# A change to a kernel

A Trainium2 kernel in raw Bass. Each change is traced through the code before it is run; then its result is given, and at the end why.

## The inputs

From the reference program:

~~~python
D_MODEL = 1024
BATCH = 1
SEQ = 512
DEPTH = 2
HEAD_DIM = 64
EPS = 1e-6
LRU_WIDTH = D_MODEL // 2
LRU_BLOCKS = 8
LRU_BLOCK = LRU_WIDTH // LRU_BLOCKS
LRU_CONV = 4
LRU_C = 8.0
SB_HEADS = 8
SB_WIDTH = SB_HEADS * HEAD_DIM
Q_BLOCK = 128
N_EVEN_SPLITS = 5
SWA_HEADS = D_MODEL // HEAD_DIM
SWA_KV_HEADS = 4
SWA_GROUP = SWA_HEADS // SWA_KV_HEADS
WINDOW = 128
D_FF = 2816
FFN_CONV = 3
N_EVEN = (DEPTH + 1) // 2
N_ODD = DEPTH // 2
N_A_LAYERS = DEPTH // 2
N_B_LAYERS = DEPTH - N_A_LAYERS
DIFF_HEADS = D_MODEL // (2 * HEAD_DIM)
DIL_GROUPS = ((128, 1), (512, 4), (2048, 16))
N_GROUPS = len(DIL_GROUPS)
DIL_HEADS = D_MODEL // HEAD_DIM
D_FF_2 = 4 * D_MODEL
ROPE_THETA = 10000.0
BLOCK = 128
LAM_STD = 0.1
_drawn_inputs = setup_inputs
def setup_inputs(seed=0):
    out = dict(first_inputs(seed))
    for name, value in second_inputs(seed + 1).items():
        if name != "x":
            out[name + "_2"] = value
    return out
def setup_inputs(seed=0):
    import zlib
    import numpy as np
    out = dict(_drawn_inputs(seed))
    spreads = {}
    factors = {'norm_mix_g': 6.274,
     'norm_ffn_g': 5.214,
     'ev_ba': 8.0,
     'ev_bx': 8.0,
     'ev_qn_g': 8.0,
     'ev_kn_g': 8.0,
     'od_qn_g': 8.0,
     'od_kn_g': 8.0,
     'od_sinks': 4.042,
     'ffn_conv_b': 6.882,
     'a_norm_2': 2.862,
     'a_q_gain_2': 5.462,
     'a_k_gain_2': 5.428,
     'a_lam_q1_2': 5.415,
     'a_lam_k1_2': 4.597,
     'a_sub_gain_2': 4.603,
     'kv_norm_2': 8.0,
     'kv_k_gain_2': 8.0,
     'b_norm_2': 8.0,
     'b_q_gain_2': 8.0,
     'm_norm_2': 2.729,
     'a_lam_q2_2': 3.791,
     'a_lam_k2_2': 2.979}
    for name, (base, spread) in spreads.items():
        noise = np.random.default_rng([zlib.crc32(name.encode()), seed]).standard_normal(out[name].shape)
        drawn = base * np.exp(spread * noise) if base else spread * noise
        out[name] = __import__('jax').numpy.asarray(drawn.astype(out[name].dtype))
    for name, factor in factors.items():
        out[name] = (out[name] * factor).astype(out[name].dtype)
    return out
~~~

## The kernel

This version passes the check below. Parts that the changes do not touch are left out, as marked.

~~~python
from contextlib import ExitStack
import math
import numpy as np
import concourse.bass as bass
from concourse import mybir
F32 = mybir.dt.float32
F32R = mybir.dt.float32r
BF16 = mybir.dt.bfloat16
ALU = mybir.AluOpType
ACT = mybir.ActivationFunctionType
AX = mybir.AxisListType
P = 128
S = 512
D = 1024
DC = D // P
DH = 64
NB = S // P
# ... lines 18 to 26 left out
GROUPS = 3
# ... lines 28 to 31 left out
def constants():
# ... lines 33 to 52 left out
    square = np.concatenate([
        np.eye(P, dtype=np.float32), np.ones((P, P), np.float32), heads, rot,
# ... lines 55 to 59 left out
        self.rows, self.at = 0, {}
    def add(self, name, n):
        self.at[name] = self.rows
# ... lines 63 to 77 left out
class Stage:
    unit = 0
    seen = {}
    def __init__(self, kind, n, kc, weights, rhs, gain=0, dest=0, rope=False, perm=0, gate=None, source="", layer=0, first=0):
        self.kind, self.n, self.kc, self.weights, self.rhs = kind, n, kc, weights, rhs
        self.gain, self.dest, self.rope, self.perm, self.gate = gain, dest, rope, perm, gate
# ... lines 84 to 89 stand in the diff
        self.kbase = Stage.seen.get(kind, 0)
        Stage.seen[kind] = self.kbase + n
# ... lines 92 to 94 left out
def program(nc, a, out):
    Stage.unit, Stage.seen = 0, {}
    ctx = ExitStack()
    def sb(name, shape, dt=F32, where=ctx):
        return where.enter_context(nc.sbuf_tensor(name, shape, dt))
    def sem(name):
        return ctx.enter_context(nc.semaphore(name))
    def past(n):
        return n + CR
    with ctx:
# ... lines 105 to 117 left out
        sb("to_512", [P, 8])
        raw = [sb(f"w_raw{j}", [P, DC * P]) for j in range(2)]
        whi = [sb(f"w_hi{j}", [P, DC * P], F32R) for j in range(2)]
        wlo = [sb(f"w_lo{j}", [P, DC * P], F32R) for j in range(2)]
        xT = sb("xT", [P, DC * S])
        yhi = sb("y_hi", [P, DC * S], F32R)
        y1 = ExitStack()
        with y1:
# ... lines 126 to 134 stand in the diff
        def masks_to(end, n):
            return maskb[:, (end - n) * P:end * P]
        def col(name, k=0, n=1):
            at = PT.at[name]
            return PV[:, at + k:at + k + n] if isinstance(k, int) else PV[:, bass.ds(k + at, n)]
        def gain(k):
            return PV[:, PT.at["gains"] + k:PT.at["gains"] + k + 1]
        u1 = ExitStack()
        with u1:
            hhi = sb("h_hi", [P, DC * S], F32R, u1)
# ... lines 145 to 154 stand in the diff
        sb("h_space", [P, 2 * DC * S])
        TMP = sb("tmp", [P, 8 * S])
        tmp = [TMP[:, j * S:(j + 1) * S] for j in range(8)]
        z1 = ExitStack()
        with z1:
            Z = sb("Z", [P, 36 * S], F32, z1)
        z2 = ExitStack()
        with z2:
            mhi = sb("mid_hi", [P, DC * S], F32R, z2)
            mlo = sb("mid_lo", [P, DC * S], F32R, z2)
        sb("z_space", [P, 36 * S])
        PS = ctx.enter_context(nc.psum_tensor("banks", [P, 8 * S], F32))
        bank = [PS[:, j * S:(j + 1) * S] for j in range(8)]
# ... lines 168 to 173 stand in the diff
        s_whi, s_wlo = sem("w_hi_ready"), sem("w_lo_ready")
        gemm = sem("gemm_done")
        evac = [sem("evac0"), sem("evac1")]
        bar_pe, bar_act, bar_dve = sem("bar_pe"), sem("bar_act"), sem("bar_dve")
        s_const, s_masks, s_gates, s_x, s_ini, s_out = (sem(n) for n in ("consts", "masks", "gates", "x_in", "silu_c", "out_done"))
        s_par = [sem(f"par{t}") for t in range(PT_TILES + 1)]
        s_pt, s_ptc, s_zero, s_zgate = sem("par_t"), sem("par_c"), sem("zeroed"), sem("gates_zeroed")
        s_adaw = [sem(f"ada_w{j}") for j in range(4)]
        s_c, s_ct = sem("c_in"), sem("c_t")
        s_first, s_acc, s_red = sem("ada_first"), sem("ada_sums"), sem("ada_reduced")
        s_xt, s_xc = sem("x_t"), sem("x_c")
        n_sq, n_add, n_ss, n_ln, n_rstd, n_t, n_hi, n_lod, n_lop = (
            sem("n_" + n) for n in ("sq", "add", "ss", "ln", "rstd", "t", "hi", "lo_dve", "lo_pool"))
        h_sq, h_ss, h_ln, h_rstd, h_qn, h_rot, h_a, h_b, h_out = (
            sem("h_" + n) for n in ("sq", "ss", "ln", "rstd", "qn", "rot", "a", "b", "out"))
        v_tp, v_out = sem("v_tp"), sem("v_out")
        cv = sem("conv_step")
        f_cv, f_silu, f_hi, f_lo = (sem("f_" + n) for n in ("conv", "silu", "hi", "lo"))
        r_r, r_hi, r_lo = (sem("r_" + n) for n in ("relu", "hi", "lo"))
        l_g, l_a, l_d, l_y = sem("l_gate"), sem("l_act"), sem("l_dve"), sem("l_yhi")
        dv, av = sem("dve_chain"), sem("act_chain")
        squares = tmp[5:7]
# ... lines 196 to 202 left out
        steps = []
        def gemm_stage(kind, n, kc, w, rhs, k0=0, first=0, gain=0, dest=0, rope=False, perm=0, gate=None, source=""):
# ... lines 205 to 259 left out
        steps += [("bar", None), ("attn", dict(mode="diff", base=0)), ("bar", None)]
        gemm_stage("down", 8, DC, a["a_w_o_2"][0], "y", gate=None)
        mlp(0)
        for half in range(2):
# ... lines 264 to 269 stand in the diff
            for g in range(GROUPS):
                gemm_stage("head", 4, DC, a["b_w_q_2"][0], "h", first=g * D + half * 512, gain=G_B + g, dest=4 * g, rope=True)
            steps += [("bar", None), ("attn", dict(mode="dil", base=4 * half))]
        steps.append(("bar", None))
        gemm_stage("down", 8, DC, a["b_w_o_2"][0], "y", gate=None)
        mlp(1)
        steps.append(("bar", None))
        stages = [st for k, st in steps if k == "gemm"]
# ... lines 278 to 280 left out
        at = {}
        for mode in ("swa", "diff", "dil"):
            at[mode] = {e: sem(f"{mode}_{e}") for e in
                        ("high_parts", "low_parts", "values_in", "block_scores", "reduced", "neg_max", "diagonal", "scores", "probs", "values_added", "inverted", "output", "output_high", "output_low", "max_spread", "sink_or_denominator", "squares_or_taken", "mean_square", "log_mean", "rms_scale", "difference", "normed")}
        stk = {e: sem(f"stick_{e}") for e in ("high_parts", "low_parts", "values_in", "scores", "abs", "exp", "log", "softplus", "suffix_sums", "weights", "values_added", "output_high", "output_low")}
        lam_rows = [tmp[4][:, k * 256:(k + 1) * 256] for k in range(2)]
        def par_rows():
            src = {"a_sub_gain": a["a_sub_gain_2"], "ev_conv_w": a["ev_conv_w"][0].rearrange("j n -> (j n)"),
# ... lines 289 to 325 left out
        def ada_load(sp, part, i):
            q = ada_parts[part]
            if i >= 4:
                sp.wait_ge(s_acc, past(q["before"] + i - 3))
            n = 2 + (q["before"] + i) // 4
            assert (q["before"] + i) % 4 == i % 4 and n > 0
            sp.dma_start(q["ring"][i % 4], ada_source(q["blocks"][i // DC], i % DC)).then_inc(s_adaw[i % 4], 16)
# ... lines 333 to 343 left out
        def ffn_ada(st, l):
            if st.kind != "ffn" or st.layer:
                return range(0)
# ... lines 347 to 353 stand in the diff
            return ([], list(range(DC))) if shifted[ni] else (list(range(0, DC, 2)), list(range(1, DC, 2)))
        def low_done(ni, c):
            eng = 0 if c in lows_of(ni)[0] else 1
            before = sum(len(lows_of(n)[eng]) for n in range(ni))
            return (n_lop, n_lod)[eng], before + lows_of(ni)[eng].index(c) + 1
        def norm_low(eng, done, ni, c, shift):
            eng.wait_ge(n_hi, past(DC * ni + c + 1))
            if shift:
                eng.scalar_tensor_tensor(ch(hlo, c), tmp[c], shift(c), ch(hhi, c), ALU.add, ALU.subtract).then_inc(done, 1)
            else:
                eng.tensor_tensor(ch(hlo, c), tmp[c], ch(hhi, c), ALU.subtract).then_inc(done, 1)
# ... lines 365 to 427 left out
        KDUP = 14
        ST = bank[3:5]
        VW = 3 * DH
        def room(mode):
            if mode == "dil":
                return TMP[:, 0:12 * VW], [TMP[:, 12 * VW + j * S:12 * VW + (j + 1) * S] for j in range(2)], TMP[:, 12 * VW + 2 * S:12 * VW + 3 * S]
            return zt(24, 2) if mode == "diff" else Z[:, 24 * S:24 * S + NB * VW], [zt(26 + j) for j in range(4)], zt(30)
        block = ctx.enter_context(nc.Block())
# ... lines 436 to 442 stand in the diff
                if k >= 4:
                    sp.wait_ge(s_first, 2 * (k - 3))
                sp.dma_start(ring_first[k % 4], ada_source(0, k, FIRST)).then_inc(s_adaw[k % 4], 16)
            sp.dma_start(Z[:, 0:N_MASK * P], a["masks"]).then_inc(s_masks, 16)
            sp.wait_ge(s_zgate, 1)
            for w, name in enumerate(("ev_wa", "ev_wx")):
                for b in range(2):
                    tiles = Z[64 * b:64 * b + 64, 32 * S:34 * S].rearrange("p (t w n) -> p t w n", w=2, n=P)
                    sp.dma_start(tiles[:, :, w, 64 * b:64 * b + 64],
                                 a[name][0].rearrange("(t b) k j -> b k t j", b=2)[b]).then_inc(s_gates, 16)
            def load(st, i, j):
                u = st.base + j + 2 * i
                half = st.base // 2 + i
                sp.wait_ge(s_wlo, past(u - 1))
# ... lines 457 to 466 stand in the diff
                    for i in range(4 * DC):
                        ada_load(sp, 0, i)
                if len(ffn_ada(st, 0)):
                    for l in range(st.n):
                        load(st, l // 2, l % 2)
                        for i in ffn_ada(st, l):
                            ada_load(sp, 1, i)
# ... lines 474 to 482 left out
            for t in range(NB):
                for hh in range(2):
                    sp.wait_ge(s_xc, DC + 2 * t + hh + 1)
                    sp.dma_start(out[0, t * P:(t + 1) * P, hh * S:(hh + 1) * S], zt(2 * t + hh)).then_inc(s_out, 16)
            sp.wait_ge(s_out, 16 * 2 * NB)
        @block.gpsimd
        def _(pool):
            starts(pool, [s_wlo, n_lop])
            for c in range(DC):
                pool.wait_ge(n_sq, past(c + 1))
                pool.wait_ge(n_add, past(1 + c))
                pool.tensor_tensor(sq_sum, sq_sum, squares[c % 2], ALU.add).then_inc(n_add, 1)
            def split(st, i, j):
                u = st.base + j + 2 * i
# ... lines 497 to 503 stand in the diff
                    for c in lows_of(ni)[0]:
# ... lines 505 to 507 left out
                split_before = steps[at_step - 1][0] == "norm"
# ... lines 509 to 530 left out
        @block.tensor
        def _(pe):
# ... lines 533 to 539 stand in the diff
                pe.drain().then_inc(bar_pe, 1)
                pe.wait_ge(bar_act, nbar[0])
                pe.wait_ge(bar_dve, nbar[0])
# ... lines 543 to 547 left out
            def post(st, l, par, u, half):
# ... lines 549 to 559 left out
                def vpost(part):
                    if part == "a":
                        pe.wait_ge(evac[par], past(half + 1))
# ... lines 563 to 568 left out
            def gemm_units(st):
                hi, lo = {"h": (hhi, hlo), "y": (yhi, ylo), "mid": (mhi, mlo)}[st.rhs]
                def do(this, before):
                    l, par, u, half = this
# ... lines 573 to 575 left out
                    pe.wait_ge(evac[par], past(half))
# ... lines 577 to 600 left out
            def ready(st, first, part, k):
                if not first:
                    return
                high = part == "hi"
# ... lines 605 to 610 left out
                elif st.source == "f":
                    pe.wait_ge(f_hi if high else f_lo, past(mid_base["f"] + k + 1))
                elif st.source == "r":
                    pe.wait_ge(r_hi if high else r_lo, past(mid_base["r"] + k + 1))
# ... lines 615 to 621 left out
            pe.wait_ge(s_const, 16)
# ... lines 623 to 649 left out
            def lru():
                pe.wait_ge(s_gates, 64)
                for t in range(LC):
                    for w in range(2):
                        wt = Z[:, 32 * S + (2 * t + w) * P:32 * S + (2 * t + w + 1) * P]
                        mm = pe.matmul(bank[4 * w + t], wt, zt(t), start=True, stop=True)
# ... lines 656 to 664 stand in the diff
                    for kt in chunks:
# ... lines 666 to 674 stand in the diff
                        pe.matmul(z, kl, qh, start=False, stop=True).then_inc(e["scores"], 1)
                def suffix_sums(i, par):
                    h = 2 * i + par
                    pe.wait_ge(e["softplus"], past(4 * h + NB))
                    for kt in range(NB - 1, -1, -1):
                        n = S - kt * P
                        z = stick_z(par, kt)
                        for k2 in range(NB - 1, kt, -1):
                            o = (k2 - kt) * P
                            pe.matmul(z[:, o:n], nones, zt(16 + k2)[:, 0:S - k2 * P], start=False, stop=False, skip_group_check=True)
                        pe.matmul(z, ntri, zt(16 + kt)[:, 0:n], start=False, stop=True, skip_group_check=True).then_inc(e["suffix_sums"], 1)
                def values(i, par):
                    h = 2 * i + par
                    pe.wait_ge(e["values_in"], past(i + 1))
                    for kt in range(NB - 1, -1, -1):
                        n = S - kt * P
                        pe.wait_ge(e["weights"], past(4 * h + NB - kt))
# ... lines 692 to 704 left out
            def attn(mode, base):
                e, lay, ql, fl = at[mode], layout(mode), quad_list(mode), fills(mode)
# ... lines 707 to 719 stand in the diff
                        after = [i for i in range(nf) if fl[i][0] == bk]
                        pe.wait_ge(e["reduced"], past(nf * hh + before[-1] + 1 if before else nf * (hh - 1) + after[-1] + 1))
                        if mode == "diff" and bk == 1:
                            pe.wait_ge(e["log_mean"], past(pp - 2 + par))
                        if par == 0:
# ... lines 725 to 733 stand in the diff
                                    pe.matmul(m[:, c0:c0 + n - P], q, k[:, 0:n - P], start=True, stop=True)
                                pe.matmul(m[:, c0 + n - P:c0 + n], identb[:, :], mask(M_C), start=True, stop=False)
                                mm = pe.matmul(m[:, c0 + n - P:c0 + n], q, k[:, n - P:n], start=False, stop=True)
                                continue
                            if g == 0:
                                pe.matmul(m[:, c0:c0 + n], identb[:, :], masks_to((M_C1 if mode == "swa" else M_C) + 1, n // P), start=True, stop=False)
# ... lines 740 to 743 left out
                            mm = pe.matmul(m[:, c0:c0 + n], q, k, start=False, stop=True)
                        mm.then_inc(e["block_scores"], 1)
# ... lines 746 to 754 stand in the diff
                    pe.wait_ge(e["probs"], past(nq * hh + q - 1))
                    for c0, n, c, first, masks in regions:
# ... lines 757 to 764 stand in the diff
                        for off, m in masks:
                            pe.matmul(t[:, c0 + off:c0 + off + P], identb[:, :], mask(m), start=False, stop=False, skip_group_check=True)
                        mm = pe.matmul(o, onesr[:, :], qv(diag[:, :], par * S), start=False, stop=True)
                    mm.then_inc(e["scores"], 1)
                def values(head, q):
# ... lines 770 to 773 left out
                    if q == 0:
                        pe.wait_ge(e["values_in"], past(head[0] + 1 if mode == "swa" else pp + 1 if mode == "diff" else 2 * pp + 2))
                        pe.wait_ge(e["squares_or_taken" if mode == "dil" else "output"], past(hh - 3 if mode == "swa" and par == 0 else hh - 1))
# ... lines 777 to 851 left out
        def _(act):
# ... lines 853 to 861 left out
            def bar():
# ... lines 863 to 889 left out
            def high(kc, par, u, half):
# ... lines 891 to 893 left out
            def post(st, l, par, u, half):
# ... lines 895 to 928 left out
                def down():
                    if st.squares is not None:
                        act.wait_ge(evac[par], past(half + 1))
                        act.wait_ge(n_add, past((DC + 1) * st.squares + l))
                        act.activation(squares[par], ch(xT, l), ACT.Square).then_inc(n_sq, 1)
                return {"head": head, "v": v, "gelu": gelu, "ffn": ffn, "relu": relu, "down": down}.get(st.kind, lambda: None)
            def gemm_units(st):
                def do(this, before):
                    l, par, u, half = this
                    last = isinstance(l, int) and l == st.n - 1
# ... lines 939 to 947 left out
            def norm(ni, si, scale, shift, fresh):
                if fresh:
                    act.wait_ge(n_ss, past(si))
                    act.activation(squares[0], bank[2], ACT.Ln, bias=eps, scale=1.0 / D).then_inc(n_ln, 1)
                    act.wait_ge(n_ln, past(si))
                    act.activation(rstd[:, :], squares[0], ACT.Exp, scale=-0.5).then_inc(n_rstd, 1)
                for c in range(DC):
                    act.wait_ge(n_t, past(DC * ni + c + 1))
                    if shift:
                        act.activation(ch(hhi, c), tmp[c], ACT.Identity, bias=shift(c)).then_inc(n_hi, 1)
                    else:
                        act.activation(ch(hhi, c), tmp[c], ACT.Copy).then_inc(n_hi, 1)
            def lru():
# ... lines 961 to 973 left out
                for t in range(LC):
                    act.wait_ge(l_d, 3 * LC + 3 * t + 3)
# ... lines 976 to 985 stand in the diff
                        n = S - kt * P
                        c = 4 * h + STICK_ORDER.index(kt) + 1
                        act.wait_ge(e["scores"], past(c))
                        act.wait_ge(e["exp"], past(c - 1))
                        act.activation(zt(13)[:, 0:n], stick_z(par, kt), ACT.Abs).then_inc(e["abs"], 1)
# ... lines 991 to 995 left out
                        act.activation(zt(20 + kt)[:, 0:n], zt(14)[:, 0:n], ACT.Ln, bias=1.0).then_inc(e["log"], 1)
                def weights(i, par):
                    h = 2 * i + par
                    act.wait_ge(e["values_added"], past(h))
                    for kt in range(NB - 1, -1, -1):
                        act.wait_ge(e["suffix_sums"], past(4 * h + NB - kt))
                        act.activation(zt(9 + kt)[:, 0:S - kt * P], stick_z(par, kt), ACT.Exp).then_inc(e["weights"], 1)
                def y_high(i, par):
                    r = slice(64 * par, 64 * par + 64)
                    act.wait_ge(e["values_added"], past(2 * i + par + 1))
                    act.activation(ch(yhi, i + 4)[r, :], stick_out(par), ACT.Copy).then_inc(e["output_high"], 1)
# ... lines 1007 to 1021 left out
            def attn(mode, base):
                e, lay, ql = at[mode], layout(mode), quad_list(mode)
                nq, ng = len(ql), lay["ng"]
# ... lines 1025 to 1030 stand in the diff
                        act.wait_ge(e["scores"], past(nq * 2 * (pp - 1)))
# ... lines 1032 to 1040 stand in the diff
                def take_output(head):
                    j, s, par = head
                    pp = base + j
                    act.wait_ge(e["values_added"], past(nq * (2 * pp + par + 1)))
                    act.wait_ge(e["inverted"], past(pp))
                    act.activation(extra[64 * par:64 * par + 64, :], bank[5 + par][64 - 64 * par:128 - 64 * par, :], ACT.Copy).then_inc(e["sink_or_denominator"], 1)
                    act.wait_ge(e["output_low"], past(pp))
                    act.activation(ytile[64 * par:64 * par + 64, :], bank[5 + par][64 * par:64 * par + 64, :], ACT.Copy).then_inc(e["squares_or_taken"], 1)
                def second_values(j):
                    pp = base + j
                    act.wait_ge(e["values_added"], past(nq * 2 * pp))
                    for g in range(ng):
                        src = zt(24 + 4 * g + j).rearrange("p (c d) -> p c d", d=P)[:, :, DH:P]
                        ins = act.activation(v4[:, g * NB:(g + 1) * NB, 2, :], src, ACT.Copy)
                    ins.then_inc(e["values_in"], 1)
# ... lines 1056 to 1067 left out
                def sub_high(pp):
                    act.wait_ge(e["normed"], past(pp + 1))
                    act.activation(ch(yhi, pp), ytile[:, :], ACT.Copy).then_inc(e["output_high"], 1)
                def slot(prev, cur, nxt, last, prev2):
# ... lines 1072 to 1078 left out
                    if mode == "swa":
                        act.wait_ge(e["max_spread"], past(hh + 1))
                        act.wait_ge(e["inverted"], past(3 * (pp - 1) + par + 1))
                        act.activation(extra[o, :], bank[7][o, :], ACT.Exp, bias=sinkb[o, bass.ds(4 * j + 2 * s + par, 1)]).then_inc(e["sink_or_denominator"], 1)
# ... lines 1083 to 1141 left out
        def _(dve):
# ... lines 1143 to 1146 left out
            def bar():
# ... lines 1148 to 1150 left out
                nbar[0] += 1
# ... lines 1152 to 1158 stand in the diff
                dve.wait_ge(dv2, steps_done[0])
            def add_square(si, c, par):
                dve.wait_ge(n_sq, past(DC * si + c + 1))
                dve.wait_ge(n_add, past((DC + 1) * si + 1 + c))
                dve.tensor_tensor(sq_sum, sq_sum, squares[par], ALU.add).then_inc(n_add, 1)
# ... lines 1164 to 1167 left out
            dve.memset(Z[:, 32 * S:34 * S], 0.0).then_inc(s_zgate, 1)
            dve.wait_ge(s_ini, 1)
            for k in range(DC):
                dve.wait_ge(s_xt, k + 1)
                dve.tensor_copy(ch(xT, k), bank[5 + k % 2]).then_inc(s_xc, 1)
# ... lines 1173 to 1184 left out
            dve.wait_ge(s_const, 16)
# ... lines 1186 to 1230 left out
            def post(st, l, par, u, half):
# ... lines 1232 to 1234 left out
                def conv():
# ... lines 1236 to 1238 left out
                    dve.wait_ge(evac[par], past(half + 1))
# ... lines 1240 to 1243 left out
                def head():
                    dve.wait_ge(h_rstd, past(k + 1))
                    dve.wait_ge(evac[par], past(half + 1))
                    dest = zt(st.dest + l)
                    if st.rope:
                        dve.wait_ge(h_out, past(kr))
# ... lines 1250 to 1255 stand in the diff
                        dve.wait_ge(h_a, past(kr + 1))
                        dve.wait_ge(h_b, past(kr + 1))
# ... lines 1258 to 1261 left out
                def ffn():
                    kf = st.kbase // 2 + t
                    if par == 0:
# ... lines 1265 to 1269 left out
                        dve.wait_ge(evac[0], past(half + 1))
# ... lines 1271 to 1275 left out
                    else:
# ... lines 1277 to 1281 left out
                        dve.tensor_tensor(ch(mlo, t), tmp[2], ch(mhi, t), ALU.subtract).then_inc(f_lo, 1)
                def relu():
# ... lines 1284 to 1287 left out
                    dve.tensor_tensor(ch(mlo, l), tmp[1], ch(mhi, l), ALU.subtract).then_inc(r_lo, 1)
                def down():
                    dve.wait_ge(gemm, past(u + 1))
                    dve.wait_ge(evac[par], past(half))
# ... lines 1292 to 1297 left out
                    if st.squares is not None:
                        add_square(st.squares, l, par)
                return {"conv": conv, "head": head, "v": v, "ffn": ffn, "relu": relu, "down": down}.get(st.kind, lambda: None)
            def gemm_units(st):
                def do(this, before):
                    follow = post(st, *before) if before else pending[0]
                    if follow:
# ... lines 1305 to 1310 stand in the diff
                if len(ffn_ada(st, 0)):
                    for l in range(st.n):
                        this, before = ((m, m % 2, st.base + m, (st.base + m) // 2) for m in (l, l - 1))
# ... lines 1314 to 1318 left out
            def norm(ni, si, scale, shift, fresh):
                dve.wait_ge(n_rstd, past(si))
                for c in range(DC):
                    dve.scalar_tensor_tensor(tmp[c], ch(xT, c), scale(c), rstd[:, :], ALU.mult, ALU.mult).then_inc(n_t, 1)
                for c in lows_of(ni)[1]:
                    norm_low(dve, n_lod, ni, c, shift)
            def lru():
# ... lines 1326 to 1341 left out
                for t in range(LC):
                    dve.wait_ge(l_y, t + 1)
# ... lines 1344 to 1354 stand in the diff
                def softplus(i, par, chunks):
                    h = 2 * i + par
                    for kt in chunks:
                        n = S - kt * P
                        dve.wait_ge(e["log"], past(4 * h + STICK_ORDER.index(kt) + 1))
                        dve.wait_ge(e["suffix_sums"], past(4 * h))
                        dve.scalar_tensor_tensor(zt(16 + kt)[:, 0:n], stick_z(par, kt), 0.0, zt(20 + kt)[:, 0:n], ALU.max, ALU.add).then_inc(e["softplus"], 1)
                def y_low(i, par):
                    r = slice(64 * par, 64 * par + 64)
                    dve.wait_ge(e["output_high"], past(2 * i + par + 1))
                    dve.tensor_tensor(ch(ylo, i + 4)[r, :], stick_out(par), ch(yhi, i + 4)[r, :], ALU.subtract).then_inc(e["output_low"], 1)
# ... lines 1366 to 1385 left out
            def attn(mode, base):
                e, lay, ql, fl = at[mode], layout(mode), quad_list(mode), fills(mode)
# ... lines 1388 to 1393 stand in the diff
                        for o in range(2):
                            dve.tensor_copy(zt(KDUP + kv)[64 * o:64 * o + 64, :], src)
                        dve.tensor_copy(Z[:, 18 * S + kv * 256:18 * S + (kv + 1) * 256].rearrange("p (c d) -> p c d", d=DH),
                                        zt(10 + kv // 2).rearrange("p (c d) -> p c d", d=P)[:, :, 64 * (kv % 2):64 * (kv % 2) + 64]).then_inc(s_vd, 1)
                    dve.wait_ge(s_vd, 4)
                    dve.drain().then_inc(s_kdup, 1)
                    dve.wait_ge(s_kdup, 1)
# ... lines 1401 to 1404 left out
                def values(j, s):
# ... lines 1406 to 1411 left out
                    for g in range(ng):
                        for par in range(2 if mode == "swa" else 1):
                            if mode == "swa":
                                src = Z[:, bass.ds(18 * S + j * 256, 256)].rearrange("p (c d) -> p c d", d=DH)
                            else:
                                src = zt(24 + 4 * g + j).rearrange("p (c d) -> p c d", d=P)[:, :, 64 * par:64 * par + 64]
                            ins = dve.tensor_scalar(v4[:, g * NB:(g + 1) * NB, 2 * par, :], src, 1.0, None, ALU.mult)
                    ins.then_inc(e["values_in"], 1)
                def low_parts(j, s, groups=range(ng)):
                    pp = base + lay["sub"] * j + s
# ... lines 1422 to 1431 stand in the diff
                    dve.wait_ge(e["neg_max"], past(hh))
                    for f in range(first, end):
                        bk, regions = fl[f]
                        dve.wait_ge(e["block_scores"], past(nf * hh + f + 1))
                        for c0, g, b in regions:
                            n = fill_width(mode, g, b)
                            ins = dve.tensor_reduce(m2[:, ng * b + g:ng * b + g + 1], bank[bk][:, c0:c0 + n], AX.X, ALU.max)
                        ins.then_inc(e["reduced"], 1)
                def spread(head):
# ... lines 1441 to 1444 left out
                    if mode == "dil":
                        dve.tensor_reduce(negm[:, :], m2[:, :].rearrange("p (b g) -> p b g", g=ng), AX.X, ALU.max, negate=True).then_inc(e["neg_max"], 1)
                    elif mode == "swa":
                        dve.tensor_scalar(negm[:, :], m2[:, 0:4], sinkb[:, bass.ds(4 * j + 2 * s + par, 1)], -1.0, ALU.max, ALU.mult).then_inc(e["neg_max"], 1)
# ... lines 1449 to 1454 left out
                def finish(head):
# ... lines 1456 to 1462 left out
                    if mode == "diff":
# ... lines 1464 to 1469 left out
                        else:
# ... lines 1471 to 1474 left out
                            dve.tensor_tensor(zt(32), zt(31), rec, ALU.subtract).then_inc(e["difference"], 1)
# ... lines 1476 to 1597 left out
~~~

## The check

Each version is built for the chip and then run in the instruction-level simulator with its race detector on. The run must end, and the outputs must be finite and agree with the reference within bounds. A version can fail by a data race, a semaphore race, a deadlock, NaN or inf, wrong values, a read of memory that it has not written, or a refusal by the build. The simulator fills memory that was never written with NaN and refuses most reads of bytes that still belong to an earlier tile.

## Change 1, to the kernel above

~~~diff
--- before.py
+++ after.py
@@ -84,6 +84,7 @@
         self.source, self.layer, self.first = source, layer, first
         self.next_kc = None
         self.after_stick = False
+        self.after_dil = 0
         self.squares = None
         self.base = Stage.unit
         Stage.unit += n
@@ -126,9 +127,13 @@
             ylo = sb("y_lo", [P, DC * S], F32R, y1)
         sb("y_lo_front", [P, (DC - 1) * S])
         rstd = sb("rstd", [P, S])
-        sq9 = sb("squares", [P, 6 * P + 2 * S])
+        sq9 = sb("squares", [P, 6 * P])
         ident, ones, blk64, rotm, ntri, nones = (sq9[:, k * P:(k + 1) * P] for k in range(6))
-        cosT, sinT = sq9[:, 6 * P:6 * P + S], sq9[:, 6 * P + S:6 * P + 2 * S]
+        c1 = ExitStack()
+        with c1:
+            cos_sin = sb("cos_sin", [P, 2 * S], F32, c1)
+        kz_last = sb("kz_last", [P, 2 * S], F32R)
+        cosT, sinT = cos_sin[:, 0:S], cos_sin[:, S:2 * S]
         PV = sb("params", [P, PT_TILES * P])
         def mask(m):
             return maskb[:, m * P:(m + 1) * P]
@@ -145,10 +150,7 @@
             hlo = sb("h_lo", [P, DC * S], F32R, u1)
         u2 = ExitStack()
         with u2:
-            qs_hi = sb("q_hi", [P, GROUPS * S], F32R, u2)
-            qs_lo = sb("q_lo", [P, GROUPS * S], F32R, u2)
-            ks_hi = sb("k_hi", [P, GROUPS * S], F32R, u2)
-            ks_lo = sb("k_lo", [P, GROUPS * S], F32R, u2)
+            qk = sb("qk_parts", [P, 12 * S], F32R, u2)
             diag = sb("diag", [P, 2 * S], F32R, u2)
             ytile = sb("y_tile", [P, S], F32, u2)
             extra = sb("extra", [P, S], F32, u2)
@@ -168,6 +170,19 @@
         G = bank[0:2]
         def zt(k, n=1):
             return Z[:, k * S:(k + n) * S] if isinstance(k, int) else Z[:, bass.ds(k * S, n * S)]
+        def zrows(rows, k):
+            return Z[rows, k * S:(k + 1) * S] if isinstance(k, int) else Z[rows, bass.ds(k * S, S)]
+        HALF = [slice(0, 64), slice(64, 128)]
+        def qkt(k):
+            return qk[:, k * S:(k + 1) * S]
+        def parts(mode):
+            if mode == "dil":
+                last = [whi[1][:, 0:S], whi[1][:, S:2 * S], kz_last[:, 0:S], wlo[1][:, 0:S], wlo[1][:, S:2 * S], kz_last[:, S:2 * S]]
+                return ([qkt(g) for g in range(3)], [qkt(3 + g) for g in range(3)],
+                        [[qkt(6 + g) for g in range(3)], last[0:3]], [[qkt(9 + g) for g in range(3)], last[3:6]])
+            return ([qkt(k) for k in range(2)], [qkt(2 + k) for k in range(2)],
+                    [[qkt(4 + 4 * par + k) for k in range(2)] for par in range(2)],
+                    [[qkt(6 + 4 * par + k) for k in range(2)] for par in range(2)])
         def ch(t, k, w=S):
             return t[:, k * w:(k + 1) * w] if isinstance(k, int) else t[:, bass.ds(k * w, w)]
         w_raw = [sem("w_raw0"), sem("w_raw1")]
@@ -264,6 +279,8 @@
             norm_step(lambda c: col("kv_norm", c), None, fresh=half == 0)
             for g in range(GROUPS):
                 gemm_stage("head", 4, DC, a["kv_w_2"], "h", first=g * D + half * 512, gain=G_KV + g, dest=12 + 4 * g, rope=True)
+                if half and g == 0:
+                    steps[-1][1].after_dil = sum(kind == "bar" for kind, _ in steps)
             for g in range(GROUPS):
                 gemm_stage("v", 4, DC, a["kv_w_2"], "h", first=3 * D + g * D + half * 512, dest=24 + 4 * g, perm=g)
             norm_step(lambda c: col("b_norm", c), None, fresh=False)
@@ -347,7 +364,7 @@
             part = [first for first, n in PARTS].index(st.first)
             return range(16 * part + 16 * l // st.n, 16 * part + 16 * (l + 1) // st.n)
         assert 16 * len(PARTS) == 6 * DC
-        dv2, s_kdup, s_vd = sem("dve_start"), sem("k_dup"), sem("v_rows")
+        dv2, s_kdup, s_vd, s_kzero, s_cos = sem("dve_start"), sem("k_dup"), sem("v_rows"), sem("k_zero_rows"), sem("cos_sin_in")
         eps = small[:, 60:61]
         shifted = [st[3] is not None for kind, st in steps if kind == "norm"]
         def lows_of(ni):
@@ -436,7 +453,8 @@
         @block.sync
         def _(sp):
             sp.dma_start(extra[0:DC, 0:P], a["c"].rearrange("b (r n) -> (b r) n", n=P)).then_inc(s_c, 16)
-            sp.dma_start(sq9[:, :], a["square"]).then_inc(s_const, 16)
+            sp.dma_start(sq9[:, :], a["square"][:, 0:6 * P]).then_inc(s_const, 16)
+            sp.dma_start(cos_sin[:, :], a["square"][:, 6 * P:]).then_inc(s_cos, 16)
             sp.dma_start(zt(6, 8).rearrange("p (b d) -> p b d", b=NB),
                          a["x"][0].rearrange("(b p) d -> p b d", p=P)).then_inc(s_x, 16)
             for k in range(DC):
@@ -457,10 +475,14 @@
                 sp.dma_start(raw[j][:, 0:st.kc * P].rearrange("p (c n) -> p c n", n=P), st.weights[j](i)).then_inc(w_raw[j], 16)
             for st in stages:
                 lo = 0
-                if st.base == 0 or st.after_stick:
+                if st.base == 0 or st.after_stick or st.after_dil:
                     load(st, 0, 0)
                     load(st, 0, 1)
                     lo = 1
+                if st.after_dil:
+                    for bar in (bar_pe, bar_act, bar_dve):
+                        sp.wait_ge(bar, st.after_dil)
+                    sp.dma_start(cos_sin[:, :], a["square"][:, 6 * P:]).then_inc(s_cos, 16)
                 if st.after_stick:
                     for bar in (bar_pe, bar_act, bar_dve):
                         sp.wait_ge(bar, STICK_BAR)
@@ -497,7 +519,24 @@
                 pool.wait_ge(s_whi, past(u + 1))
                 n = st.kc * P
                 pool.tensor_tensor(wlo[j][:, 0:n], raw[j][:, 0:n], whi[j][:, 0:n], ALU.subtract).then_inc(s_wlo, 1)
+            def zero_rows(n_bars, dil):
+                pool.wait_ge(bar_pe, n_bars)
+                pool.wait_ge(bar_act, n_bars)
+                pool.wait_ge(bar_dve, n_bars)
+                if dil:
+                    todo = [qk[64:128, 6 * S:12 * S], whi[1][0:64, :], wlo[1][0:64, :], kz_last[0:64, :]]
+                else:
+                    todo = [qk[64:128, 4 * S:8 * S], qk[0:64, 8 * S:12 * S]]
+                for rows in todo:
+                    pool.memset(rows.bitcast(F32), 0.0).then_inc(s_kzero, 1)
+                    zeroed[0] += 1
+                    pool.wait_ge(s_kzero, zeroed[0])
+            n_bars, zeroed = 0, [0]
             for at_step, (kind, st) in enumerate(steps):
+                if kind == "bar":
+                    n_bars += 1
+                if kind in ("stick", "attn"):
+                    zero_rows(n_bars, kind == "attn" and st["mode"] == "dil")
                 if kind == "norm":
                     split(next(s for k, s in steps[at_step:] if k == "gemm"), 0, 0)
                     ni, _, _, shift, _ = st
@@ -533,7 +572,11 @@
             starts(pe, [at[m][e] for m in at for e in ("block_scores", "scores", "values_added", "max_spread", "mean_square")] + [stk[e] for e in ("scores", "suffix_sums", "values_added")]
                    + [h_ss, h_rot, v_tp, n_ss, gemm])
             nbar = [0]
+            zeroed = [0]
             pending = [None]
+            def zero_rows_in(n):
+                zeroed[0] += n
+                pe.wait_ge(s_kzero, zeroed[0])
             def bar():
                 flush()
                 nbar[0] += 1
@@ -656,9 +699,10 @@
                         mm.then_inc(l_g, 1)
             def stick():
                 e = stk
+                q_hi, q_lo, k_hi, k_lo = parts("stick")
+                zero_rows_in(2)
                 def scores(i, par, chunks):
                     h = 2 * i + par
-                    r = slice(64 * par, 64 * par + 64)
                     if par == 0:
                         pe.wait_ge(e["low_parts"], past(2 * i + 2))
                     pe.wait_ge(e["weights"], past(4 * (h - 1)))
@@ -666,9 +710,8 @@
                         if kt == NB - 1:
                             pe.wait_ge(e["output_low"], past(h - 1))
                         z = stick_z(par, kt)
-                        at_ = (i % 2) * S
-                        kh, kl = (t[r, at_ + kt * P:at_ + (kt + 1) * P] for t in (ks_hi, ks_lo))
-                        qh, ql = (t[r, at_ + kt * P:at_ + S] for t in (qs_hi, qs_lo))
+                        kh, kl = (t[par][i % 2][:, kt * P:(kt + 1) * P] for t in (k_hi, k_lo))
+                        qh, ql = (t[i % 2][:, kt * P:S] for t in (q_hi, q_lo))
                         pe.matmul(z, kh, qh, start=True, stop=False)
                         pe.matmul(z, kh, ql, start=False, stop=False)
                         pe.matmul(z[:, 0:P], identb[:, :], mask(T_S), start=False, stop=False, skip_group_check=True)
@@ -707,13 +750,14 @@
                 nq, ng, nf = len(ql), lay["ng"], len(fl)
                 vals, probs, _ = room(mode)
                 np_ = min(nq, len(probs))
+                q_hi, q_lo, k_hi, k_lo = parts(mode)
+                zero_rows_in(4 if mode == "dil" else 2)
                 def pair_of(head):
                     j, s, par = head
                     return base + lay["sub"] * j + s, s, par
                 def maxima(head, first=0, end=nf):
                     pp, s, par = pair_of(head)
                     hh = 2 * pp + par
-                    r = slice(64 * par, 64 * par + 64)
                     for f in range(first, end):
                         bk, regions = fl[f]
                         before = [i for i in range(f) if fl[i][0] == bk]
@@ -725,9 +769,9 @@
                             pe.wait_ge(e["high_parts"], past(2 * ng * pp + 2 * regions[-1][1] + 2))
                         for c0, g, b in regions:
                             n = fill_width(mode, g, b)
-                            at_ = (s if ng == 1 else g) * S
-                            q = qs_hi[r, at_ + b * P:at_ + (b + 1) * P]
-                            k = ks_hi[r, at_ + (b + 1) * P - n:at_ + (b + 1) * P]
+                            t = s if ng == 1 else g
+                            q = q_hi[t][:, b * P:(b + 1) * P]
+                            k = k_hi[par][t][:, (b + 1) * P - n:(b + 1) * P]
                             m = bank[bk]
                             if mode == "diff":
                                 if b:
@@ -746,9 +790,8 @@
                 def scores(head, q):
                     pp, s, par = pair_of(head)
                     hh = 2 * pp + par
-                    r = slice(64 * par, 64 * par + 64)
                     g, regions = ql[q]
-                    at_ = (s if ng == 1 else g) * S
+                    own = s if ng == 1 else g
                     t = ST[q % 2]
                     if par == 0:
                         pe.wait_ge(e["low_parts"], past(2 * ng * pp + 2 * g + 2))
@@ -757,8 +800,8 @@
                         kv = perm(g, c, P, c * P)
                         qv = perm(g, c, n, first)
                         o = t[:, c0:c0 + n]
-                        kh, kl = kv(ks_hi[r, :], at_), kv(ks_lo[r, :], at_)
-                        qh, ql_ = qv(qs_hi[r, :], at_), qv(qs_lo[r, :], at_)
+                        kh, kl = kv(k_hi[par][own], 0), kv(k_lo[par][own], 0)
+                        qh, ql_ = qv(q_hi[own], 0), qv(q_lo[own], 0)
                         pe.matmul(o, kh, qh, start=True, stop=False)
                         pe.matmul(o, kh, ql_, start=False, stop=False)
                         pe.matmul(o, kl, qh, start=False, stop=False)
@@ -976,10 +1019,13 @@
                     act.activation(ch(yhi, t), zt(16 + t), ACT.Copy).then_inc(l_y, 1)
             def stick():
                 e = stk
+                q_hi, _, k_hi, _ = parts("stick")
                 def high_parts(i):
                     act.wait_ge(e["scores"], past(8 * (i - 1)))
-                    act.activation(ch(qs_hi, i % 2), zt(i + 24), ACT.Copy).then_inc(e["high_parts"], 1)
-                    act.activation(ch(ks_hi, i % 2), zt(i + 28), ACT.Copy).then_inc(e["high_parts"], 1)
+                    act.activation(q_hi[i % 2], zt(i + 24), ACT.Copy).then_inc(e["high_parts"], 1)
+                    for r, t in zip(HALF, k_hi):
+                        ins = act.activation(t[i % 2][r, :], zrows(r, i + 28), ACT.Copy)
+                    ins.then_inc(e["high_parts"], 1)
                 def logarithm(i, par, chunks):
                     h = 2 * i + par
                     for kt in chunks:
@@ -1025,6 +1071,7 @@
                 vals, probs, rec = room(mode)
                 np_ = min(nq, len(probs))
                 last_quad = [max(q for q in range(nq) if ql[q][0] == g) for g in range(ng)]
+                q_hi, _, k_hi, _ = parts(mode)
                 def high_parts(j, s, g):
                     pp = base + lay["sub"] * j + s
                     if ng == 1:
@@ -1032,9 +1079,10 @@
                     else:
                         act.wait_ge(e["scores"], past(nq * (2 * pp - 1) + last_quad[g] + 1))
                     k = s if ng == 1 else g
-                    act.activation(ch(qs_hi, k), zt(lay["q"](j, s, g)), ACT.Copy).then_inc(e["high_parts"], 1)
-                    src = zt(KDUP + j) if mode == "swa" else zt(lay["k"](j, s, g))
-                    act.activation(ch(ks_hi, k), src, ACT.Copy).then_inc(e["high_parts"], 1)
+                    act.activation(q_hi[k], zt(lay["q"](j, s, g)), ACT.Copy).then_inc(e["high_parts"], 1)
+                    for r, t in zip(HALF, k_hi):
+                        ins = act.activation(t[k][r, :], zrows(r, KDUP + j if mode == "swa" else lay["k"](j, s, g)), ACT.Copy)
+                    ins.then_inc(e["high_parts"], 1)
                 def y_high(pp):
                     act.wait_ge(e["output"], past(pp + 1 if mode == "dil" else 2 * pp + 2))
                     act.activation(ch(yhi, pp), ytile[:, :], ACT.Copy).then_inc(e["output_high"], 1)
@@ -1152,7 +1200,7 @@
                 dve.drain().then_inc(bar_dve, 1)
                 dve.wait_ge(bar_pe, nbar[0])
                 dve.wait_ge(bar_act, nbar[0])
-            steps_done = [0]
+            steps_done, cos_loads = [0], [16]
             def link(ins):
                 steps_done[0] += 1
                 ins.then_inc(dv2, 1)
@@ -1250,6 +1298,7 @@
                     dve.scalar_tensor_tensor(tmp[2] if st.rope else dest, tmp[1], gain(st.gain), tmp[6], ALU.mult, ALU.mult).then_inc(h_qn, 1)
                     if st.rope:
                         dve.wait_ge(h_qn, past(k + 1))
+                        dve.wait_ge(s_cos, cos_loads[0])
                         dve.tensor_tensor(tmp[7], tmp[2], cosT, ALU.mult).then_inc(h_a, 1)
                         dve.wait_ge(h_rot, past(kr + 1))
                         dve.tensor_tensor(tmp[5], bank[3], sinT, ALU.mult).then_inc(h_b, 1)
@@ -1305,6 +1354,8 @@
                         follow()
                     if isinstance(this[0], int) and this[0] == st.n - 1:
                         pending[0] = post(st, *this)
+                if st.after_dil:
+                    cos_loads[0] += 16
                 if st.squares is not None:
                     dve.wait_ge(n_ss, past(st.squares))
                     dve.memset(sq_sum, 0.0).then_inc(n_add, 1)
@@ -1344,11 +1395,14 @@
                     dve.tensor_tensor(ch(ylo, t), zt(16 + t), ch(yhi, t), ALU.subtract)
             def stick():
                 e = stk
+                q_hi, q_lo, k_hi, k_lo = parts("stick")
                 def low_parts(i):
                     dve.wait_ge(e["high_parts"], past(2 * i + 1))
-                    dve.tensor_tensor(ch(qs_lo, i % 2), zt(i + 24), ch(qs_hi, i % 2), ALU.subtract).then_inc(e["low_parts"], 1)
+                    dve.tensor_tensor(q_lo[i % 2], zt(i + 24), q_hi[i % 2], ALU.subtract).then_inc(e["low_parts"], 1)
                     dve.wait_ge(e["high_parts"], past(2 * i + 2))
-                    dve.tensor_tensor(ch(ks_lo, i % 2), zt(i + 28), ch(ks_hi, i % 2), ALU.subtract).then_inc(e["low_parts"], 1)
+                    for r, high, low in zip(HALF, k_hi, k_lo):
+                        ins = dve.tensor_tensor(low[i % 2][r, :], zrows(r, i + 28), high[i % 2][r, :], ALU.subtract)
+                    ins.then_inc(e["low_parts"], 1)
                 def values(i):
                     dve.wait_ge(e["values_added"], past(2 * i))
                     dve.tensor_scalar(zt(8), zt(i + 32), 1.0, None, ALU.mult).then_inc(e["values_in"], 1)
@@ -1388,6 +1442,7 @@
                 nq, ng, nf = len(ql), lay["ng"], len(fl)
                 vals, probs, rec = room(mode)
                 i3 = ident.rearrange("p (o n) -> p o n", o=1).to_broadcast([P, NB, P])
+                q_hi, q_lo, k_hi, k_lo = parts(mode)
                 if mode == "swa":
                     for kv in range(4):
                         src = zt(8 + kv // 2)[64 * (kv % 2):64 * (kv % 2) + 64, :]
@@ -1422,10 +1477,11 @@
                     for g in groups:
                         k = s if ng == 1 else g
                         dve.wait_ge(e["high_parts"], past(2 * ng * pp + 2 * g + 1))
-                        dve.tensor_tensor(ch(qs_lo, k), zt(lay["q"](j, s, g)), ch(qs_hi, k), ALU.subtract).then_inc(e["low_parts"], 1)
+                        dve.tensor_tensor(q_lo[k], zt(lay["q"](j, s, g)), q_hi[k], ALU.subtract).then_inc(e["low_parts"], 1)
                         dve.wait_ge(e["high_parts"], past(2 * ng * pp + 2 * g + 2))
-                        src = zt(KDUP + j) if mode == "swa" else zt(lay["k"](j, s, g))
-                        dve.tensor_tensor(ch(ks_lo, k), src, ch(ks_hi, k), ALU.subtract).then_inc(e["low_parts"], 1)
+                        for r, high, low in zip(HALF, k_hi, k_lo):
+                            ins = dve.tensor_tensor(low[k][r, :], zrows(r, KDUP + j if mode == "swa" else lay["k"](j, s, g)), high[k][r, :], ALU.subtract)
+                        ins.then_inc(e["low_parts"], 1)
                 def reduce(head, first=0, end=nf):
                     j, s, par = head
                     hh = 2 * (base + lay["sub"] * j + s) + par
~~~

### Trace

1. The hunks, in the diff's order.
   - `Stage` gains `after_dil`.
   - `sq9` shrinks from 6P+2S to 6P columns. `cos_sin` (2S) is allocated and freed in `c1`, and `kz_last` (2S, F32R) follows it.
   - The four q/k tensors (12S columns) become one `qk` of 12S.
   - `zrows`, `HALF`, `qkt` and `parts` are new. In dil mode `parts` uses `whi[1]`, `wlo[1]` and `kz_last`.
   - The first kv head stage of half 1 gets a bar count. `s_kzero` and `s_cos` are new.
   - Sync loads cos/sin apart, and again after the first dil.
   - Pool gains `zero_rows`; PE gains `zero_rows_in` and contracts over 128 rows.
   - ACT and DVE write K by halves. DVE's rope waits `s_cos`.

2. Space. `sq9` was 768+1024 columns; now it is 768, with 1024 shared by `cos_sin` and `kz_last`. `qk` equals 4·3·S. The sum does not grow, and the freed `c1` range lies directly under `kz_last`, the same device as `y1` and `y_lo_front`.

3. Do the slots overlap? For swa, diff and stick: q_hi 0,1; q_lo 2,3; par 0 k_hi 4,5 and k_lo 6,7; par 1 k_hi 8,9 and k_lo 10,11. Memset covers rows 64:128 of 4S:8S (par 0) and rows 0:64 of 8S:12S (par 1). ACT and DVE fill the opposite halves through `zip(HALF, k_hi)`. For dil: q 0..5, par 0 k 6..11, par 1 k in `whi[1]` (1024 columns = 2S), `wlo[1]` and `kz_last`. The four memsets cover rows 64:128 of 6S:12S and rows 0:64 of the other three. Every byte of each K operand has one writer.

4. Do the products keep their value? Head par 1 multiplies rows 0:64 of q, which belong to the other head, by zeros. Those q rows are finite, being fully written by `act.activation(q_hi[k], ...)` and the DVE subtraction. The sum equals the old 64-row product.

5. Could two slots be too few where three stood? For `ng == 1` the index is `s`, and the ACT wait `past(nq * 2 * (pp - 1))` frees only pairs up to pp-2, so two alternating slots are what that wait supports. `sinkb` index `4 * j + 2 * s + par` also bounds s to 0 and 1 for swa. In stick the index is `i % 2`; the old plain slices built on `(i % 2) * S`, without `bass.ds`, show i to be a Python int.

6. Counts of `s_kzero`. Pool waits its own count after each memset: 2, 4, 6 through stick, swa and diff, then 10 and 14 for the two dils. PE adds 2, 2, 2, 4, 4 in the same step order before its first matmul. The semaphore starts at 0 and neither side uses `past`; the values meet.

7. Can the memset hit bytes still read? Pool waits `bar_pe`, `bar_act` and `bar_dve` at the bar count so far, and each bar is signalled from a drain (PE's and DVE's are printed). The Trainium skill's PSUM page says a drain waits for the engine to go fully idle. For dil the bar stands directly before the attn step, so the previous gemm's reads of `whi[1]` and `wlo[1]` are over.

8. Could a prefetch of the next stage write `whi[1]` during attention? The head stages have n=4, so the last unit is l=3, parity 1, and the next unit is parity 0. Pool's early split is `split(next(...), 0, 0)`, buffer 0. Sync's two early loads go only to `raw`. ACT's prefetch lines are left out; the printed indices point to buffer 0.

9. `kz_last` against `cos_sin`. In half 0, rope reads cos before the bar, which flushes pending posts. Pool then zeroes and ACT and DVE write. In half 1, Sync loads units 0 and 1, waits the three bars at `after_dil`, then reloads. Is there a bar between dil 0 and that stage? `norm_step` is left out, but ACT's `norm` writes `hhi`, which aliases `qk`, after waiting only on `n_t`, and DVE writes `tmp[c]` over dil's values after waiting only on `n_rstd`. Those printed waits order nothing against PE, so the step ordering must come from a bar inside `norm_step`. It is counted, since the sum is taken after the stage is appended.

10. `s_cos` values: 16 from the start load, 32 after the reload. `cos_loads[0] += 16` runs when the half 1 stage is emitted, after the bar has flushed older posts. The second increment follows bars that DVE reached after waiting for 16. No wait is ambiguous.

11. Can Sync or Pool close a cycle? Sync's bar wait comes after all loads of earlier stages and the first pair of this one, which is what the norm's early split needs. Pool's new waits need earlier gemms, whose splits Pool has already issued. Lines 509 to 530 are left out, so a late split there is not visible.

12. Increments only on the second half-write: ScalarE and VectorE queues are strict FIFO according to the PSUM page, and `second_values` signals its last copy alike. PE's waits still read 2 per group, and the increments remain 2 (one for Q, one for K). Reuse in dil waits for par 1's scores in that group, which follow par 0's.

13. Legality. DVE's two inputs share rows `r`, hence one start quadrant. Pool's memset touches SBUF only, through `bitcast(F32)`. PE then reads these bytes as F32R; zero is the same pattern in both. Whether the builder demands an F32R producer is something the Trainium skill does not say. `perm` gets an S-wide slice at offset 0; the old g=2 at offset 2S of 3S had the same room to its end.

14. Weighing: no printed line yields a fault. The riskiest access is the reload of `cos_sin` over `kz_last`, closed by `sp.wait_ge(bar, st.after_dil)` and `dve.wait_ge(s_cos, cos_loads[0])`. Residual doubt lies in the bitcast memset and the unseen prefetch lines. The forecast is a pass.

Verdict before the run: it passes the check (chance of passing: 77 in 100).

### Result

The version passed the check. It also gave the right result on a Trainium2 chip.

## Why change 1 passed

A near version failed with a data race:

~~~text
RaceCondition: Serialization hazard (Pool instruction with Q7 core 0 writing SBUF partitions 64-79 then Pool instruction with Q7 core 4 writing SBUF partitions 64-79): the earlier instruction is Pool instruction #34 and engine Pool is only synchronized with Pool instructions through #33 when the current instruction issues; two Q7 cores both reading, or both writing, the same 16 SBUF partitions at the same time can corrupt data and hang the Pool engine (seen on trn2 hardware). Make the Pool engine wait for the earlier instruction's completion before it issues the current one.
Earlier instruction:
[cut]
~~~

From that version to this one:

~~~diff
--- before.py
+++ after.py
@@ -525,13 +525,12 @@
                 pool.wait_ge(bar_dve, n_bars)
                 if dil:
-                    pool.memset(qk[64:128, 6 * S:12 * S].bitcast(F32), 0.0)
-                    pool.memset(whi[1][0:64, :].bitcast(F32), 0.0)
-                    pool.memset(wlo[1][0:64, :].bitcast(F32), 0.0)
-                    ins = pool.memset(kz_last[0:64, :].bitcast(F32), 0.0)
+                    todo = [qk[64:128, 6 * S:12 * S], whi[1][0:64, :], wlo[1][0:64, :], kz_last[0:64, :]]
                 else:
-                    pool.memset(qk[64:128, 4 * S:8 * S].bitcast(F32), 0.0)
-                    ins = pool.memset(qk[0:64, 8 * S:12 * S].bitcast(F32), 0.0)
-                ins.then_inc(s_kzero, 1)
-            n_bars = 0
+                    todo = [qk[64:128, 4 * S:8 * S], qk[0:64, 8 * S:12 * S]]
+                for rows in todo:
+                    pool.memset(rows.bitcast(F32), 0.0).then_inc(s_kzero, 1)
+                    zeroed[0] += 1
+                    pool.wait_ge(s_kzero, zeroed[0])
+            n_bars, zeroed = 0, [0]
             for at_step, (kind, st) in enumerate(steps):
                 if kind == "bar":
@@ -576,6 +575,6 @@
             zeroed = [0]
             pending = [None]
-            def zero_rows_in():
-                zeroed[0] += 1
+            def zero_rows_in(n):
+                zeroed[0] += n
                 pe.wait_ge(s_kzero, zeroed[0])
             def bar():
@@ -702,5 +701,5 @@
                 e = stk
                 q_hi, q_lo, k_hi, k_lo = parts("stick")
-                zero_rows_in()
+                zero_rows_in(2)
                 def scores(i, par, chunks):
                     h = 2 * i + par
@@ -753,5 +752,5 @@
                 np_ = min(nq, len(probs))
                 q_hi, q_lo, k_hi, k_lo = parts(mode)
-                zero_rows_in()
+                zero_rows_in(4 if mode == "dil" else 2)
                 def pair_of(head):
                     j, s, par = head
~~~

The place most likely to break was Pool's new memsets on half the partitions. The rule comes from the message: two Q7 cores writing the same 16 partitions at once can corrupt data and hang Pool, so Pool must wait for the earlier instruction's completion. Cores count from the operand's start partition. In `qk[64:128, 4 * S:8 * S]` core 0 therefore writes partitions 64-79; in a Pool instruction over all 128 partitions core 4 does.

In the near version that first memset had no increment, and Pool waited on no memset. The message has Pool synchronized only through #33 when the later instruction issues. That later one is not `qk[0:64, 8 * S:12 * S]`, whose 64 rows stop before partition 64. It is likely a following full-height operation such as `split`'s `tensor_tensor`; the message does not name it.

Here every memset carries `.then_inc(s_kzero, 1)`, followed by `pool.wait_ge(s_kzero, zeroed[0])`. The wait after the last one also covers whatever Pool issues next. Towards earlier Pool work, the waits on `bar_pe`, `bar_act` and `bar_dve` stand in front of the memsets. The GPSIMD page agrees that consecutive Pool instructions are no barrier between cores, though it speaks of reads.

The trace in hindsight. Step 6 came closest to the deciding line: it counted "Pool waits its own count after each memset" (2, 4, 6, 10, 14, recounted), but used it only for PE's wait. No step asked whether two Q7 cores could meet on partitions 64-79; step 13 checked Pool's memset only for memory, cast and zero pattern. So the forecast was right without closing the real risk.

The result settles step 13's doubt over the bitcast memset read as F32R, and step 11's over a late split. Step 9's bar inside `norm_step`, step 8's ACT prefetch and step 6's order of steps rested on left-out lines or inference.

To carry over. When a change adds Pool instructions whose operands start at another partition than their Pool neighbours, map each core's 16 partitions from the operand's start and check that Pool waits for the earlier one's completion wherever different cores share them, including the instruction after the last new one.
